# A change to a kernel

A Trainium2 kernel in Tile. Each change is traced through the code before it is run; then its result is given, and at the end why.

## The inputs

From the reference program:

~~~python
D_MODEL = 2048
BATCH = 1
SEQ = 512
DEPTH = 2
CHUNK = 64
Q_BLOCK = 128
ROPE_THETA = 500000.0
NORM_EPS = 1e-6
NEG_INF = -1e30
PLE_DIM = 256
HEAD_DIM = 128
A_HEADS = 6
A_Q_RANK = 384
A_KV_RANK = 256
A_NOPE = 128
A_ROPE = 64
A_V = 128
A_WIDTH = A_HEADS * A_V
B_HEADS = 5
B_WIDTH = B_HEADS * HEAD_DIM
IDX_HEADS = 8
IDX_DIM = 64
TOPK_MAX = 256
C_HEADS = 5
C_QK = 64
C_V = 128
C_WIDTH = C_HEADS * C_V
D_MIX = A_WIDTH + B_WIDTH + C_WIDTH
IN_SPLITS = (A_Q_RANK, A_KV_RANK, A_ROPE, A_WIDTH,
             B_WIDTH, B_WIDTH, B_WIDTH, IDX_HEADS * IDX_DIM, IDX_DIM, IDX_HEADS, B_WIDTH,
             C_HEADS * 2 * C_QK, C_HEADS * 2 * C_QK, C_WIDTH, C_WIDTH)
D_IN = sum(IN_SPLITS)
kernel_name = "hybrid_mla_dsa_diff_streaming_block"
_drawn_inputs = setup_inputs
def setup_inputs(seed: int = 0) -> dict:
    key = jax.random.key(seed)
    ks = jax.random.split(key, 20)
    f32 = jnp.float32
    nrm = lambda k, shape, sc: jax.random.normal(k, shape, f32) * sc
    x = nrm(ks[0], (BATCH, SEQ, D_MODEL), 1.0)
    p = nrm(ks[1], (DEPTH, BATCH, SEQ, PLE_DIM), 1.0)
    start = jax.random.randint(ks[2], (BATCH, 1), 0, 64, dtype=jnp.int32) * CHUNK
    positions = (start + jnp.arange(SEQ, dtype=jnp.int32)[None, :]).astype(jnp.int32)
    return {
        "x": x,
        "p": p,
        "positions": positions,
        "w_in": nrm(ks[3], (DEPTH, D_MODEL, D_IN), D_MODEL ** -0.5),
        "w_uq": nrm(ks[4], (DEPTH, A_Q_RANK, A_HEADS * (A_NOPE + A_ROPE)), A_Q_RANK ** -0.5),
        "w_ukv": nrm(ks[5], (DEPTH, A_KV_RANK, A_HEADS * (A_NOPE + A_V)), A_KV_RANK ** -0.5),
        "w_o": nrm(ks[6], (DEPTH, D_MIX, D_MODEL), D_MIX ** -0.5),
        "norm_g": 1.0 + nrm(ks[7], (DEPTH, D_MODEL), 0.02),
        "q_norm_g": 1.0 + nrm(ks[8], (DEPTH, A_Q_RANK), 0.02),
        "kv_norm_g": 1.0 + nrm(ks[9], (DEPTH, A_KV_RANK), 0.02),
        "lam_q1": nrm(ks[10], (DEPTH, C_QK), 0.1),
        "lam_k1": nrm(ks[11], (DEPTH, C_QK), 0.1),
        "lam_q2": nrm(ks[12], (DEPTH, C_QK), 0.1),
        "lam_k2": nrm(ks[13], (DEPTH, C_QK), 0.1),
        "subln_g": 1.0 + nrm(ks[14], (DEPTH, C_V), 0.02),
        "w_ple": nrm(ks[15], (DEPTH, PLE_DIM, D_MODEL), PLE_DIM ** -0.5),
        "w_pg": nrm(ks[16], (DEPTH, D_MODEL, D_MODEL), D_MODEL ** -0.5),
        "final_g": 1.0 + nrm(ks[17], (D_MODEL,), 0.02),
    }
def setup_inputs(seed=0):
    import zlib
    import numpy as np
    out = dict(_drawn_inputs(seed))
    spreads = {}
    factors = {'norm_g': 3.819,
     'q_norm_g': 8.0,
     'kv_norm_g': 8.0,
     'lam_q1': 3.705,
     'lam_k1': 5.165,
     'subln_g': 8.0,
     'final_g': 7.986,
     'lam_q2': 8.0,
     'lam_k2': 3.418}
    for name, (base, spread) in spreads.items():
        noise = np.random.default_rng([zlib.crc32(name.encode()), seed]).standard_normal(out[name].shape)
        drawn = base * np.exp(spread * noise) if base else spread * noise
        out[name] = __import__('jax').numpy.asarray(drawn.astype(out[name].dtype))
    for name, factor in factors.items():
        out[name] = (out[name] * factor).astype(out[name].dtype)
    return out
~~~

## The kernel

This version passes the check below. Parts that the changes do not touch are left out, as marked.

~~~python
import math
from contextlib import ExitStack
import numpy as np
import concourse.bass as bass
import concourse.tile as tile
from concourse import mybir
from concourse.masks import make_identity
from concourse._compat import with_exitstack
F32 = mybir.dt.float32
F32R = mybir.dt.float32r
BF16 = mybir.dt.bfloat16
I32 = mybir.dt.int32
AF = mybir.ActivationFunctionType
ALU = mybir.AluOpType
AX = mybir.AxisListType
PSUM = bass.MemoryType.PSUM
DEPTH, SEQ, D = 2, 512, 2048
KT = D // 128
NB = SEQ // 128
PLE = 256
EPS = 1e-6
NEG = -1e30
TAKEN = -3e38
A_H, B_H, C_H, I_H = 6, 5, 5, 8
SC_A = 192 ** -0.5
SC_B = 128 ** -0.5
SC_C = 64 ** -0.5
LAM_INIT = [0.8 - 0.6 * math.exp(-0.3 * i) for i in range(DEPTH)]
O_CQ, O_CKV, O_KR, O_GA = 0, 384, 640, 704
O_QB = O_GA + 768
O_KB, O_VB = O_QB + 640, O_QB + 1280
O_QI = O_QB + 1920
O_KI = O_QI + 512
O_WI = O_KI + 64
O_GB = O_WI + 8
O_QC = O_GB + 640
O_KC, O_VC, O_GC = O_QC + 640, O_QC + 1280, O_QC + 1920
# ... lines 38 to 45 left out
FREQ, FIRST = rope_order()
PERM_A = np.where(FIRST == 1, FREQ, FREQ + 32)
PERM_B = np.concatenate([np.where(FIRST[:32] == 1, FREQ[:32] // 2, FREQ[:32] // 2 + 16), np.arange(32, 128)])
PERM_C = np.concatenate([np.where(FIRST[:16] == 1, FREQ[:16] // 4, FREQ[:16] // 4 + 8), np.arange(16, 64)])
PERM_C2 = np.concatenate([PERM_C, PERM_C + 64])
SWAP = [i ^ 8 for i in range(32)]
# ... lines 52 to 75 left out
IN_TILES = in_tiles()
IN_GROUPS = [
    [("cq", 0), ("cq", 1), ("cq", 2), ("krki", 0)],
    [("vb", 1)],
    [("ckv", 0), ("ckv", 1), ("qi", 0), ("qi", 1)],
    [("qi", 2), ("qi", 3), ("qc", 0), ("kc", 0)],
    [("vc", 0)],
    [("vc", 1)],
    [("vb", 0)],
    [("qc", 1), ("kc", 1), ("qc", 2), ("kc", 2)],
    [("qc", 3), ("kc", 3), ("qc", 4), ("kc", 4)],
    [("qb", 0), ("kb", 0), ("qb", 1), ("kb", 1)],
    [("qb", 2), ("kb", 2), ("qb", 3), ("kb", 3)],
    [("qb", 4), ("kb", 4), ("ga", 0), ("ga", 1)],
    [("ga", 2), ("ga", 3), ("ga", 4), ("ga", 5)],
    [("gc", 0), ("gc", 1), ("gc", 2), ("gc", 3)],
    [("gc", 4), ("gb", 0), ("gb", 1), ("gb", 2)],
    [("gb", 3), ("gb", 4)],
]
GROUP_COLS = [np.concatenate([IN_TILES[x] for x in g]) for g in IN_GROUPS]
N_SLOTS = 66
N_TMP = 5
SHARE = 0.42
GAP = object()
MIX_ORDER = list(range(0, 6)) + list(range(11, 16)) + list(range(6, 11))
class Stream:
    def __init__(self, shapes):
        self.off, o = [], 0
        for kt, cols in shapes:
            self.off.append((o, kt, cols))
            o += 128 * kt * cols
        self.size = o
S_IN = Stream([(2, len(c)) for c in GROUP_COLS for _ in range(8)])
S_D = Stream([(2, 512) for _ in range(32)])
S_PLE = Stream([(2, 512) for _ in range(4)])
S_UQ = Stream([(kt, 384) for _ in range(3) for kt in (2, 1)])
S_UKV = Stream([(2, 512) for _ in range(3)])
CC_NG, CC_QG, CC_KVG, CC_SUB, CC_FIN = 0, 32, 38, 42, 44
N_CC = 60
def host_arrays(inputs):
    a = {k: np.asarray(v) for k, v in inputs.items()}
    def chunks(w, cols):
        k = w.shape[0] // 128
        x = w[:, cols].reshape(k // 2, 2, 128, len(cols))
        return x.transpose(0, 2, 1, 3).reshape(-1)
# ... lines 121 to 129 left out
    for i in range(DEPTH):
        q, kv = [], []
        for j in range(3):
            h = (2 * j, 2 * j + 1)
            cols = np.concatenate([192 * x + np.arange(128) for x in h] + [192 * x + 128 + PERM_A for x in h])
            x = a["w_uq"][i][:, cols].reshape(3, 128, 384)
            q += [x[:2].transpose(1, 0, 2).reshape(-1), x[2].reshape(-1)]
            cols = np.concatenate([256 * x + np.arange(128) for x in h] + [256 * x + 128 + np.arange(128) for x in h])
            kv.append(a["w_ukv"][i][:, cols].reshape(2, 128, 512).transpose(1, 0, 2).reshape(-1))
        uq.append(np.concatenate(q))
        ukv.append(np.concatenate(kv))
    def col(g):
        return g.reshape(-1, 128).T
# ... lines 143 to 148 left out
    for half in range(2):
# ... lines 150 to 153 left out
    for half in range(2):
# ... lines 155 to 164 left out
def trunk(ctx: ExitStack, tc: tile.TileContext, t, out):
    nc = tc.nc
    PE, ACT, DVE, POOL = nc.tensor, nc.scalar, nc.vector, nc.gpsimd
    const = ctx.enter_context(tc.tile_pool(name="const", bufs=1))
    big = ctx.enter_context(tc.tile_pool(name="big", bufs=N_SLOTS))
    dram = ctx.enter_context(tc.tile_pool(name="dram", bufs=1, space=bass.MemoryType.DRAM))
    wts = ctx.enter_context(tc.tile_pool(name="wts", bufs=3))
    work = ctx.enter_context(tc.tile_pool(name="work", bufs=2))
    small = ctx.enter_context(tc.tile_pool(name="small", bufs=8))
    psum = ctx.enter_context(tc.tile_pool(name="psum", bufs=4, space=PSUM))
    def f32(ap):
        return ap.bitcast(F32)
    def slot(dt=F32):
        return big.tile([128, 512], dt, name="g", tag="g")
    def tmp():
        return work.tile([128, 512], F32, name="t", tag="t", bufs=N_TMP)
    def at():
        return psum.tile([128, 512], F32, name="at", tag="at")
    def pp():
        return psum.tile([128, 512], F32, name="pp", tag="pp")
    def sm(n=1):
        return small.tile([128, 4], F32, name="sm", tag="sm", bufs=24)[:, :n]
    identf = const.tile([128, 128], F32, name="identf")
    make_identity(nc, identf)
    identb = const.tile([128, 128], BF16, name="identb")
    DVE.tensor_copy(identb, identf)
    ones = const.tile([128, 2], F32R, name="ones")
    DVE.tensor_copy(ones, identf[:, 0:1].to_broadcast([128, 2]))
    DVE.tensor_scalar(ones, f32(ones), 0.0, 1.0, op0=ALU.mult, op1=ALU.add)
    maskb = const.tile([128, 64], BF16, name="maskb")
    DVE.memset(maskb, 0.0)
    DVE.memset(maskb[0:64], NEG)
    cc = const.tile([128, N_CC], F32, name="cc")
    nc.sync.dma_start(cc, t["cc"])
    rc = const.tile([128, 8], F32, name="rc")
    nc.sync.dma_start(rc, t["rc"])
    def split_into(hi, lo, src):
        ACT.activation(hi, src, AF.Copy)
        DVE.tensor_tensor(lo, src, f32(hi), op=ALU.subtract)
    def split(src):
        hi, lo = slot(F32R), slot(F32R)
        split_into(hi, lo, src)
        return hi, lo
    acc = const.tile([128, 512], F32, name="acc")
    def add_square(src, first):
        if first:
            ACT.activation(acc, src, AF.Square)
        else:
            s = tmp()
            ACT.activation(s, src, AF.Square)
            POOL.tensor_tensor(acc, acc, s, op=ALU.add)
    def col_sums(parts):
        ps = at()
# ... lines 218 to 220 left out
        return ps[:, 0:2 * NB:2]
    def rsqrt(dst, src, n, size):
        DVE.tensor_scalar(dst[:, :n], src, 1.0 / size, EPS, op0=ALU.mult, op1=ALU.add)
        ACT.activation(dst[:, :n], dst[:, :n], AF.Sqrt)
        DVE.reciprocal(dst[:, :n], dst[:, :n])
    def spread(cols):
        ps = at()
        for b in range(NB):
            PE.transpose(ps[:, 128 * b:128 * b + 128], cols[:, b:b + 1].to_broadcast([128, 128]), identf)
        return ps
    def chunk(name, layer, stream, idx, gcols=None):
        off, kt, cols = stream.off[idx]
        raw = wts.tile([128, 1024], F32, name="wr", tag="wr")[:, :kt * cols]
        src = t[name]
        nc.sync.dma_start(raw, bass.AP(tensor=src.tensor, offset=src.offset + layer * stream.size + off,
                                       ap=[[kt * cols, 128], [1, kt * cols]]))
        res = []
        for k in range(kt):
            r = raw[:, k * cols:(k + 1) * cols]
            hi = wts.tile([128, 512], F32R, name="wh", tag="wh", bufs=4)[:, :cols]
            lo = wts.tile([128, 512], F32R, name="wl", tag="wl", bufs=4)[:, :cols]
            if gcols is None:
                ACT.activation(hi, r, AF.Copy)
                DVE.tensor_tensor(lo, r, f32(hi), op=ALU.subtract)
            else:
                g = gcols[k]
                ACT.activation(hi, r, AF.Copy, scale=g)
                DVE.scalar_tensor_tensor(lo, r, g, f32(hi), op0=ALU.mult, op1=ALU.subtract)
            res.append((hi, lo))
        return res
    def mm3(ps, l, r, start, stop):
        PE.matmul(ps, l[0], r[0], start=start, stop=False)
        PE.matmul(ps, l[0], r[1], start=False, stop=False)
        PE.matmul(ps, l[1], r[0], start=False, stop=stop)
    def mm_us(n):
        return max(0.107, n * 0.000422)
    def cut(x, s):
        return (x[0][:, s], x[1][:, s])
    streams, done = [], set()
# ... lines 260 to 283 left out
    def finish(key):
        while key not in done:
            for s in list(streams):
                s.step()
    def steps(nm, last):
        return [(m, k) for m in range(nm) for k in range(2)] if last else [(m, k) for k in range(2) for m in range(nm)]
    def group_t(name, layer, stream, first, nm, src, gcol=None):
        ps = [pp() for _ in range(nm)]
        for c in range(8):
# ... lines 293 to 299 left out
        yield ps
    def group_tok(name, layer, stream, first, n, src, gcol):
        ps = [pp() for _ in range(NB)]
        for c in range(8):
            g = [cc[:, gcol + 2 * c + k:gcol + 2 * c + k + 1] for k in range(2)]
            w = chunk(name, layer, stream, first + c, g)
            for b, k in steps(NB, c == 7):
                mm3(ps[b][:, :n], cut(src(2 * c + k), slice(128 * b, 128 * b + 128)), w[k],
                    c == 0 and k == 0, c == 7 and k == 1)
            pump(24 * mm_us(n))
            yield c
        yield ps
    hs = {}
    def input_tile(k):
        for j in range(len(hs), min(k + 5, KT)):
            raw = slot()
            nc.sync.dma_start(raw, t["x"][128 * j:128 * j + 128, :])
            hs[j] = split(raw)
            add_square(raw, j == 0)
        return hs[k]
    lam_c = const.tile([128, DEPTH], F32, name="lam_c")
    sub_c = const.tile([128, DEPTH], F32, name="sub_c")
# ... lines 322 to 336 left out
    cosA = const.tile([128, 512], F32, name="cosA")
    sinA = const.tile([128, 512], F32, name="sinA")
    def angles():
        posi = work.tile([128, 512], I32, name="posi", tag="e", bufs=2)
        nc.sync.dma_start(posi, bass.AP(tensor=t["positions"].tensor, offset=t["positions"].offset,
                                        ap=[[0, 128], [1, 512]]))
        ang = slot()
        DVE.tensor_copy(ang, posi)
        DVE.tensor_scalar(ang, ang, rc[:, 0:1], None, op0=ALU.mult)
        magic = 1.5 * 2.0 ** 23
        for r, quarter in ((sinA, 0.0), (cosA, 0.25)):
            n = slot()
            DVE.tensor_scalar(n, ang, 1.0 / (2 * math.pi), quarter, op0=ALU.mult, op1=ALU.add)
            DVE.tensor_scalar(n, n, magic, magic, op0=ALU.add, op1=ALU.subtract)
            DVE.scalar_tensor_tensor(r, n, -6.28125, ang, op0=ALU.mult, op1=ALU.add)
            DVE.scalar_tensor_tensor(r, n, -1.93500518798828125e-3, r, op0=ALU.mult, op1=ALU.add)
            DVE.scalar_tensor_tensor(r, n, -3.0199159819567529e-7, r, op0=ALU.mult, op1=ALU.add)
            if quarter:
                DVE.tensor_scalar(r, r, math.pi / 2, None, op0=ALU.add)
            DVE.tensor_scalar(r, r, 3.1415925, -3.1415925, op0=ALU.min, op1=ALU.max)
            ACT.activation(r, r, AF.Sin)
        DVE.tensor_scalar(sinA, sinA, rc[:, 1:2], None, op0=ALU.mult)
    def table(kind, R):
        m = 2 if kind == "b" else 4
        c = work.tile([128, 512], F32, name="cos", tag="cos", bufs=1)
        s = work.tile([128, 512], F32, name="sin", tag="sin", bufs=1)
        DVE.tensor_scalar(c, cosA, rc[:, m:m + 1], rc[:, m + 1:m + 2], op0=ALU.mult, op1=ALU.add)
        DVE.tensor_tensor(c, c, R, op=ALU.mult)
        DVE.scalar_tensor_tensor(s, sinA, rc[:, m:m + 1], R, op0=ALU.mult, op1=ALU.mult)
        return c, s
    def rope(src, cs, rows=slice(0, 128)):
        a, b = tmp(), tmp()
        DVE.stream_shuffle(b[rows], src[rows], SWAP)
        DVE.tensor_tensor(a[rows], src[rows], cs[0][rows], op=ALU.mult)
        POOL.tensor_tensor(b[rows], b[rows], cs[1][rows], op=ALU.mult)
        POOL.tensor_tensor(a[rows], a[rows], b[rows], op=ALU.add)
        return a
    BO = [128 * (i * (i + 1) // 2) for i in range(NB)]
    KO = [0, 512, 896, 1152]
    def soft(ps, n, scale, e):
        st = sm(4)
        DVE.tensor_reduce(st[:, 0:1], ps[:, :n], op=ALU.max, axis=AX.X)
        DVE.tensor_scalar(st[:, 1:2], st[:, 0:1], -scale, None, op0=ALU.mult)
        ACT.activation(e, ps[:, :n], AF.Exp, bias=st[:, 1:2], scale=scale, accum_out=st[:, 2:3])
        DVE.reciprocal(st[:, 3:4], st[:, 2:3])
        return st[:, 3:4]
    def causal(ps, i):
        PE.matmul(ps[:, 128 * i + 64:128 * i + 128], identb, maskb, start=False, stop=True)
    def attend(probs, v):
        th = work.tile([128, 1280], F32R, name="th", tag="th", bufs=1)
        tl = work.tile([128, 1280], F32R, name="tl", tag="tl", bufs=1)
        for kb in range(NB):
            n = 128 * (NB - kb)
            ps = at()
            for i in range(kb, NB):
                PE.transpose(ps[:, 128 * (i - kb):128 * (i - kb) + 128],
                             probs[:, BO[i] + 128 * kb:BO[i] + 128 * kb + 128], identf)
            split_into(th[:, KO[kb]:KO[kb] + n], tl[:, KO[kb]:KO[kb] + n], ps[:, :n])
            yield 0.107 * (NB - kb)
        yield GAP
        po = at()
        for kb in range(NB):
            s = slice(KO[kb], KO[kb] + 128 * (NB - kb))
            mm3(po[:, 128 * kb:], v(kb), (th[:, s], tl[:, s]), kb == 0, kb == NB - 1)
        attend.po = po
        yield 1.8
    def new_probs():
        return work.tile([128, 1280], F32, name="e", tag="e", bufs=2)
    h = None
    for L in range(DEPTH):
        done.clear()
        streams.clear()
        ng = CC_NG + 16 * L
        rcol = const.tile([128, 4], F32, name=f"rcol{L}")
        R = work.tile([128, 512], F32, name="R", tag="R", bufs=1)
        tabA = (cosA, sinA)
        tab = {}
        z = {}
        get_h = input_tile if L == 0 else h.__getitem__
        def factors():
            rsqrt(rcol, col_sums(split(acc)), 4, D)
            yield
            ACT.activation(R, spread(rcol), AF.Copy)
            tab["c"] = table("c", R)
            yield
        vdram = {k: dram.tile([128, NB, 640], F32, name=k + "_d", tag=k + "_d") for k in ("vb", "vc")}
        odram = {}
        lat, qi, qk = {}, {}, {}
        kr = ki = wi = None
        def rotated(nm, kind):
            return split(rope(z[nm], tab[kind]))
        def take(nm):
            nonlocal kr, ki, wi
            kind, j = nm
            if kind in ("cq", "ckv"):
                zj = slot()
                DVE.tensor_tensor(zj, z[nm], R, op=ALU.mult)
                lat[nm] = zj
            elif kind == "krki":
                kr = (slot(F32R), slot(F32R))
                ki = (slot(F32R), slot(F32R))
                y = tmp()
                DVE.tensor_tensor(y[0:64], z[nm][0:64], R[0:64], op=ALU.mult)
                y1 = rope(y, tabA, slice(0, 64))
                y2 = rope(z[nm], tab["c"], slice(64, 128))
                for dst, src, s in ((kr, y1, slice(0, 64)), (ki, y2, slice(64, 128))):
                    for o in (s, slice(64 - s.start, 128 - s.start)):
                        ACT.activation(dst[0][o], src[s], AF.Copy)
                        DVE.tensor_tensor(dst[1][o], src[s], f32(dst[0][s]), op=ALU.subtract)
            elif kind in ("vb", "vc"):
                c0, n = (0, 384) if j == 0 else (384, 256)
                for b in range(NB):
                    r = tmp()
                    ACT.activation(r[:, :n], z[nm][b][:, :n], AF.Copy, scale=rcol[:, b:b + 1])
                    nc.sync.dma_start(vdram[kind][:, b, c0:c0 + n], r[:, :n])
                if nm == ("vb", 1):
                    wi = const.tile([128, NB, 8], F32, name=f"wi{L}")
                    for b in range(NB):
                        DVE.tensor_scalar(wi[:, b], z[nm][b][:, 256:264], rcol[:, b:b + 1], None, op0=ALU.mult)
            elif kind == "qi":
                qi[j] = rotated(nm, "c")
            elif kind in ("qc", "kc"):
                qk[nm] = rotated(nm, "c")
            elif kind in ("qb", "kb"):
                if "b" not in tab:
                    tab["b"] = table("b", R)
                qk[nm] = rotated(nm, "b")
            else:
                gate(kind, j)
            done.add(nm)
        def value_parts(kind, x):
            raw = slot()
            nc.sync.dma_start(raw.rearrange("p (b d) -> p b d", b=NB), vdram[kind][:, :, 128 * x:128 * x + 128])
            p = split(raw)
            return lambda kb: cut(p, slice(128 * kb, 128 * kb + 128))
        def put_out(m, po):
            o = tmp()
            ACT.activation(o, po, AF.Copy)
            odram[m] = dram.tile([128, 512], F32, name=f"o{m}_d", tag=f"o{m}_d")
            nc.sync.dma_start(odram[m], o)
            done.add(("out", m))
        def latents(kind, n, size):
            total = slot()
            ACT.activation(total, lat[kind, 0], AF.Square)
            for j in range(1, n):
                s = tmp()
                ACT.activation(s, lat[kind, j], AF.Square)
                DVE.tensor_tensor(total, total, s, op=ALU.add)
            parts = split(total)
            yield GAP
            r = sm(4)
            rsqrt(r, col_sums(parts), 4, size)
            yield 0.9
            yield GAP
            rb = spread(r)
            res = []
            for j in range(n):
                zj = lat[kind, j]
                DVE.tensor_tensor(zj, zj, rb, op=ALU.mult)
                res.append(split(zj))
            lat[kind] = res
            yield 0.5
        def mla():
            yield ("cq", 2)
            yield from latents("cq", 3, 384)
            yield ("krki", 0)
            yield ("ckv", 1)
            yield from latents("ckv", 2, 256)
            yield GAP
            cq, ckv = lat["cq"], lat["ckv"]
            for j in range(3):
                g = [cc[:, CC_QG + 3 * L + k:CC_QG + 3 * L + k + 1] for k in range(3)]
                w = chunk("w_uq", L, S_UQ, 2 * j, g[:2]) + chunk("w_uq", L, S_UQ, 2 * j + 1, g[2:])
                q = []
                for m in range(3):
                    ps = at()
                    for k in range(3):
                        mm3(ps, cut(w[k], slice(128 * m, 128 * m + 128)), cq[k], k == 0, k == 2)
                    q.append(split(ps) if m < 2 else split(rope(ps, tabA)))
                    yield 1.95
                g = [cc[:, CC_KVG + 2 * L + k:CC_KVG + 2 * L + k + 1] for k in range(2)]
                w = chunk("w_ukv", L, S_UKV, j, g)
                kn = []
                for m in range(2):
                    ps = at()
                    for k in range(2):
                        mm3(ps, cut(w[k], slice(128 * m, 128 * m + 128)), ckv[k], k == 0, k == 1)
                    kn.append(split(ps))
                    yield 1.3
                vp = []
                for b2 in range(2):
                    ps = at()
                    for b in range(2):
                        bs = slice(128 * (2 * b2 + b), 128 * (2 * b2 + b) + 128)
                        for k in range(2):
                            mm3(ps[:, 256 * b:256 * b + 256], cut(ckv[k], bs), cut(w[k], slice(256, 512)),
                                k == 0, k == 1)
                    vp.append(split(ps))
                    yield 1.3
                for x in range(2):
                    probs = new_probs()
                    rs = slice(64 * x, 64 * x + 64)
                    for i in range(NB):
                        n = 128 * (i + 1)
                        ps = at()
                        qs = slice(128 * i, 128 * i + 128)
                        mm3(ps[:, :n], cut(q[x], qs), cut(kn[x], slice(0, n)), True, False)
                        mm3(ps[:, :n], (q[2][0][rs, qs], q[2][1][rs, qs]), (kr[0][rs, :n], kr[1][rs, :n]),
                            False, False)
                        causal(ps, i)
                        e = probs[:, BO[i]:BO[i] + n]
                        r = soft(ps, n, SC_A, e)
                        DVE.tensor_scalar(e, e, r, None, op0=ALU.mult)
                        yield 6 * mm_us(n)
                    yield GAP
                    def v(kb, x=x):
                        o = 256 * (kb % 2) + 128 * x
                        return cut(vp[kb // 2], slice(o, o + 128))
                    yield from attend(probs, v)
                    put_out(2 * j + x, attend.po)
        bias = {}
        def indexer():
            yield ("krki", 0)
            yield ("vb", 1)
            score = {}
            for x in range(I_H):
                if x % 2 == 0:
                    yield ("qi", x // 2)
                    yield GAP
                rs = slice(64 * (x % 2), 64 * (x % 2) + 64)
                for i in range(1, NB):
                    n = 128 * (i + 1)
                    ps = at()
                    qs = slice(128 * i, 128 * i + 128)
                    q = qi[x // 2]
                    mm3(ps[:, :n], (q[0][rs, qs], q[1][rs, qs]), (ki[0][rs, :n], ki[1][rs, :n]), True, True)
                    rl = tmp()
                    ACT.activation(rl[:, :n], ps[:, :n], AF.Relu)
                    if x == 0:
                        score[i] = slot()
                        DVE.tensor_scalar(score[i][:, :n], rl[:, :n], wi[:, i, x:x + 1], None, op0=ALU.mult)
                    else:
                        DVE.scalar_tensor_tensor(score[i][:, :n], rl[:, :n], wi[:, i, x:x + 1], score[i][:, :n],
                                                 op0=ALU.mult, op1=ALU.add)
                    yield 3 * mm_us(n)
            for i in range(1, NB):
                DVE.memset(score[i][0:64, 128 * i + 64:128 * i + 128], NEG)
            for _ in range(16):
                for i in range(1, NB):
                    n = 128 * (i + 1)
                    top = small.tile([128, 8], F32, name="top", tag="top", bufs=6)
                    DVE.max(top, score[i][:, :n])
                    DVE.match_replace(score[i][:, :n], top, score[i][:, :n], TAKEN)
                yield GAP
            for i in range(1, NB):
                n = 128 * (i + 1)
                bias[i] = work.tile([128, 512], BF16, name=f"bias{i}", tag=f"bias{i}", bufs=1)
                DVE.tensor_scalar(bias[i][:, :n], score[i][:, :n], 0.5 * TAKEN, NEG, op0=ALU.is_gt, op1=ALU.mult)
            done.add(("bias", 0))
        csum = const.tile([128, 4 * C_H], F32, name=f"csum{L}")
        def diff():
            for x in range(C_H):
                yield ("kc", x)
                yield ("vc", 0 if x < 3 else 1)
                q, k = qk["qc", x], qk["kc", x]
                v = value_parts("vc", x)
                probs = new_probs()
                for i in range(NB):
# ... lines 605 to 609 left out
                    for c in range(2):
                        rs = slice(64 * c, 64 * c + 64)
                        ps = at()
                        mm3(ps[:, :n], (q[0][rs, qs], q[1][rs, qs]), (k[0][rs, :n], k[1][rs, :n]), True, False)
                        causal(ps, i)
                        rr.append(soft(ps, n, SC_C, (e, e2)[c]))
                    DVE.tensor_scalar(e2, e2, rr[1], lam_c[:, L:L + 1], op0=ALU.mult, op1=ALU.mult)
                    DVE.scalar_tensor_tensor(e, e, rr[0], e2, op0=ALU.mult, op1=ALU.subtract)
                    yield 6 * mm_us(n)
                yield GAP
                yield from attend(probs, v)
                s = tmp()
                ACT.activation(s, attend.po, AF.Square)
# ... lines 623 to 629 left out
        def dsa():
            yield ("bias", 0)
            for x in range(B_H):
                yield ("kb", x)
                yield ("vb", 0 if x < 3 else 1)
                q, k = qk["qb", x], qk["kb", x]
                v = value_parts("vb", x)
                probs = new_probs()
                for i in range(NB):
                    n = 128 * (i + 1)
                    qs = slice(128 * i, 128 * i + 128)
                    ps = at()
                    mm3(ps[:, :n], cut(q, qs), cut(k, slice(0, n)), True, False)
                    if i == 0:
                        causal(ps, i)
                    else:
                        PE.matmul(ps[:, :n], identb, bias[i][:, :n], start=False, stop=True)
                    e = probs[:, BO[i]:BO[i] + n]
                    r = soft(ps, n, SC_B, e)
                    DVE.tensor_scalar(e, e, r, None, op0=ALU.mult)
                    yield 3 * mm_us(n) + n * 0.000422
                yield GAP
                yield from attend(probs, v)
                put_out(6 + x, attend.po)
        def mixers():
            yield from mla()
            yield from diff()
            yield from dsa()
        mixed = {}
        def gate(kind, x):
            m = {"ga": 0, "gb": 6, "gc": 11}[kind] + x
            s = tmp()
            DVE.tensor_tensor(s, z[kind, x], R, op=ALU.mult)
            ACT.activation(s, s, AF.Silu)
            finish(("out", m))
            o = slot()
            nc.sync.dma_start(o, odram[m])
            if kind == "gc":
                finish(("csum", 0))
                rb = spread(csum[:, 4 * x:4 * x + 4])
                DVE.tensor_tensor(o, o, rb, op=ALU.mult)
                DVE.scalar_tensor_tensor(o, o, sub_c[:, L:L + 1], s, op0=ALU.mult, op1=ALU.mult)
            else:
                POOL.tensor_tensor(o, o, s, op=ALU.mult)
            mixed[m] = split(o)
        fac = factors()
        Side(mixers(), SHARE)
        Side(indexer(), SHARE)
        for gi, names in enumerate(IN_GROUPS):
            if names[0][0] in ("vb", "vc"):
                gen = group_tok("w_in", L, S_IN, 8 * gi, len(IN_TILES[names[0]]), get_h, ng)
            else:
# ... lines 682 to 698 left out
        pl = [work.tile([128, 1280], F32R, name="th", tag="th", bufs=1),
              work.tile([128, 1280], F32R, name="tl", tag="tl", bufs=1)]
# ... lines 701 to 725 left out
        mixed = mix = None
# ... lines 727 to 742 left out
    rcol = const.tile([128, 4], F32, name="rcolF")
    rsqrt(rcol, col_sums(split(acc)), 4, D)
    R = work.tile([128, 512], F32, name="R", tag="R", bufs=1)
# ... lines 746 to 749 left out
def kernel(**inputs):
# ... lines 751 to 754 left out
    for name, a in host_arrays(inputs).items():
        arrays[f"in_{name}_dram"] = a
        aps[name] = nc.dram_tensor(f"in_{name}_dram", a.shape, mybir.dt.from_np(a.dtype), kind="ExternalInput").ap()
    out = nc.dram_tensor("out_0_dram", (D, SEQ), F32, kind="ExternalOutput").ap()
    with tile.TileContext(nc) as tc:
# ... lines 760 to 763 left out
~~~

## The check

Each version is built for the chip and then run in the instruction-level simulator with its race detector on. The run must end, and the outputs must be finite and agree with the reference within bounds. A version can fail by a data race, a semaphore race, a deadlock, NaN or inf, wrong values, a read of memory that it has not written, or a refusal by the build. The simulator fills memory that was never written with NaN and refuses most reads of bytes that still belong to an earlier tile. Tile gives a tile its slot at its first write; tiles of one tag take their slots in the order in which the code first writes them, while other ready work may be reordered; a deadlock over slots is found when the kernel is built. The race detector takes semaphore waits and drains, with what follows from them, as order. Queue order serves between TensorE's matmuls and transposes, except in the row-tile case below; on another engine it does not order a compute instruction's write after an earlier compute instruction's read, whatever the distance. It also counts as data races, when nothing orders them, two engines on one PSUM bank and 32-partition quadrant, reads included; two matmuls from different row tiles of one tiling mode into one bank and quadrant; and two Pool instructions in which different Q7 cores both read or both write the same 16 partitions, the cores being counted from each operand's start partition. A wait on an engine's compute instruction covers its earlier compute instructions. Most reads of SBUF or PSUM bytes last written under another tensor's name are refused, padding included.

## Change 1, to the kernel above

~~~diff
--- before.py
+++ after.py
@@ -76,12 +76,12 @@
 IN_TILES = in_tiles()
 IN_GROUPS = [
     [("cq", 0), ("cq", 1), ("cq", 2), ("krki", 0)],
+    [("ckv", 0), ("ckv", 1), ("qi", 0), ("qi", 1)],
     [("vb", 1)],
-    [("ckv", 0), ("ckv", 1), ("qi", 0), ("qi", 1)],
-    [("qi", 2), ("qi", 3), ("qc", 0), ("kc", 0)],
     [("vc", 0)],
     [("vc", 1)],
     [("vb", 0)],
+    [("qi", 2), ("qi", 3), ("qc", 0), ("kc", 0)],
     [("qc", 1), ("kc", 1), ("qc", 2), ("kc", 2)],
     [("qc", 3), ("kc", 3), ("qc", 4), ("kc", 4)],
     [("qb", 0), ("kb", 0), ("qb", 1), ("kb", 1)],
@@ -93,9 +93,10 @@
     [("gb", 3), ("gb", 4)],
 ]
 GROUP_COLS = [np.concatenate([IN_TILES[x] for x in g]) for g in IN_GROUPS]
-N_SLOTS = 66
+N_SLOTS = 59
+N_RAW = 8
 N_TMP = 5
-SHARE = 0.42
+SHARE = 0.55
 GAP = object()
 MIX_ORDER = list(range(0, 6)) + list(range(11, 16)) + list(range(6, 11))
 class Stream:
@@ -109,7 +110,7 @@
 S_D = Stream([(2, 512) for _ in range(32)])
 S_PLE = Stream([(2, 512) for _ in range(4)])
 S_UQ = Stream([(kt, 384) for _ in range(3) for kt in (2, 1)])
-S_UKV = Stream([(2, 512) for _ in range(3)])
+S_UKV = Stream([(2, n) for _ in range(3) for n in (384, 128)])
 CC_NG, CC_QG, CC_KVG, CC_SUB, CC_FIN = 0, 32, 38, 42, 44
 N_CC = 60
 def host_arrays(inputs):
@@ -134,8 +135,8 @@
             cols = np.concatenate([192 * x + np.arange(128) for x in h] + [192 * x + 128 + PERM_A for x in h])
             x = a["w_uq"][i][:, cols].reshape(3, 128, 384)
             q += [x[:2].transpose(1, 0, 2).reshape(-1), x[2].reshape(-1)]
-            cols = np.concatenate([256 * x + np.arange(128) for x in h] + [256 * x + 128 + np.arange(128) for x in h])
-            kv.append(a["w_ukv"][i][:, cols].reshape(2, 128, 512).transpose(1, 0, 2).reshape(-1))
+            cols = np.concatenate([256 * h[0] + np.arange(128)] + [256 * x + 128 + np.arange(128) for x in h])
+            kv += [chunks(a["w_ukv"][i], cols), chunks(a["w_ukv"][i], 256 * h[1] + np.arange(128))]
         uq.append(np.concatenate(q))
         ukv.append(np.concatenate(kv))
     def col(g):
@@ -178,12 +179,16 @@
         return big.tile([128, 512], dt, name="g", tag="g")
     def tmp():
         return work.tile([128, 512], F32, name="t", tag="t", bufs=N_TMP)
+    def raw_slot(dt=F32):
+        return big.tile([128, 512], dt, name="z", tag="z", bufs=N_RAW)
+    def fetched():
+        return work.tile([128, 512], F32, name="v", tag="v", bufs=2)
     def at():
         return psum.tile([128, 512], F32, name="at", tag="at")
     def pp():
         return psum.tile([128, 512], F32, name="pp", tag="pp")
     def sm(n=1):
-        return small.tile([128, 4], F32, name="sm", tag="sm", bufs=24)[:, :n]
+        return small.tile([128, 4], F32, name="sm", tag="sm", bufs=16)[:, :n]
     identf = const.tile([128, 128], F32, name="identf")
     make_identity(nc, identf)
     identb = const.tile([128, 128], BF16, name="identb")
@@ -201,6 +206,27 @@
     def split_into(hi, lo, src):
         ACT.activation(hi, src, AF.Copy)
         DVE.tensor_tensor(lo, src, f32(hi), op=ALU.subtract)
+    TOP, LOW = slice(0, 64), slice(64, 128)
+    def stack(y):
+        res = []
+        for a, b in ((TOP, LOW), (LOW, TOP)):
+            o = slot(F32R)
+            ACT.activation(o[a], y[a], AF.Copy)
+            DVE.tensor_tensor(o[b], y[a], f32(o[a]), op=ALU.subtract)
+            res.append(o)
+        return res
+    def twice(y, half, lo=None):
+        a, b = (TOP, LOW) if half == 0 else (LOW, TOP)
+        hi = slot(F32R)
+        ACT.activation(hi[a], y[a], AF.Copy)
+        ACT.activation(hi[b], y[a], AF.Copy)
+        both = lo is None
+        if both:
+            lo = slot(F32R)
+        DVE.tensor_tensor(lo[a], y[a], f32(hi[a]), op=ALU.subtract)
+        if both:
+            DVE.tensor_tensor(lo[b], y[a], f32(hi[a]), op=ALU.subtract)
+        return hi, lo
     def split(src):
         hi, lo = slot(F32R), slot(F32R)
         split_into(hi, lo, src)
@@ -252,6 +278,10 @@
         PE.matmul(ps, l[0], r[0], start=start, stop=False)
         PE.matmul(ps, l[0], r[1], start=False, stop=False)
         PE.matmul(ps, l[1], r[0], start=False, stop=stop)
+    def mm2(ps, q, qs, hi, lo, n, half, start, stop):
+        a = TOP if half == 0 else LOW
+        PE.matmul(ps, q[:, qs], hi[:, :n], start=start, stop=False)
+        PE.matmul(ps, q[a, qs], lo[a, :n], start=False, stop=stop)
     def mm_us(n):
         return max(0.107, n * 0.000422)
     def cut(x, s):
@@ -311,11 +341,16 @@
         yield ps
     hs = {}
     def input_tile(k):
-        for j in range(len(hs), min(k + 5, KT)):
-            raw = slot()
-            nc.sync.dma_start(raw, t["x"][128 * j:128 * j + 128, :])
-            hs[j] = split(raw)
-            add_square(raw, j == 0)
+        while len(hs) < min(k + 4, KT):
+            j = len(hs)
+            tag = ("e", "th", "tl")[j // 2 % 3]
+            raw = work.tile([128, 1280], F32, name="x", tag=tag, bufs=1)
+            nc.sync.dma_start(raw[:, :1024].rearrange("p (k n) -> p k n", k=2),
+                              t["x"][128 * j:128 * j + 256, :].rearrange("(k p) n -> p k n", k=2))
+            for i in range(2):
+                hs[j + i] = split(raw[:, 512 * i:512 * i + 512])
+            for i in range(2):
+                add_square(raw[:, 512 * i:512 * i + 512], j + i == 0)
         return hs[k]
     lam_c = const.tile([128, DEPTH], F32, name="lam_c")
     sub_c = const.tile([128, DEPTH], F32, name="sub_c")
@@ -337,7 +372,7 @@
     cosA = const.tile([128, 512], F32, name="cosA")
     sinA = const.tile([128, 512], F32, name="sinA")
     def angles():
-        posi = work.tile([128, 512], I32, name="posi", tag="e", bufs=2)
+        posi = work.tile([128, 512], I32, name="posi", tag="e", bufs=1)
         nc.sync.dma_start(posi, bass.AP(tensor=t["positions"].tensor, offset=t["positions"].offset,
                                         ap=[[0, 128], [1, 512]]))
         ang = slot()
@@ -364,10 +399,10 @@
         DVE.tensor_tensor(c, c, R, op=ALU.mult)
         DVE.scalar_tensor_tensor(s, sinA, rc[:, m:m + 1], R, op0=ALU.mult, op1=ALU.mult)
         return c, s
-    def rope(src, cs, rows=slice(0, 128)):
+    def rope(src, cs, rows=slice(0, 128), eng=POOL):
         a, b = tmp(), tmp()
         DVE.stream_shuffle(b[rows], src[rows], SWAP)
-        DVE.tensor_tensor(a[rows], src[rows], cs[0][rows], op=ALU.mult)
+        eng.tensor_tensor(a[rows], src[rows], cs[0][rows], op=ALU.mult)
         POOL.tensor_tensor(b[rows], b[rows], cs[1][rows], op=ALU.mult)
         POOL.tensor_tensor(a[rows], a[rows], b[rows], op=ALU.add)
         return a
@@ -401,7 +436,7 @@
         attend.po = po
         yield 1.8
     def new_probs():
-        return work.tile([128, 1280], F32, name="e", tag="e", bufs=2)
+        return work.tile([128, 1280], F32, name="e", tag="e", bufs=1)
     h = None
     for L in range(DEPTH):
         done.clear()
@@ -421,67 +456,49 @@
             yield
         vdram = {k: dram.tile([128, NB, 640], F32, name=k + "_d", tag=k + "_d") for k in ("vb", "vc")}
         odram = {}
-        lat, qi, qk = {}, {}, {}
-        kr = ki = wi = None
-        def rotated(nm, kind):
-            return split(rope(z[nm], tab[kind]))
+        raw = {}
+        keys = {}
+        wi = None
         def take(nm):
-            nonlocal kr, ki, wi
+            nonlocal wi
             kind, j = nm
-            if kind in ("cq", "ckv"):
-                zj = slot()
-                DVE.tensor_tensor(zj, z[nm], R, op=ALU.mult)
-                lat[nm] = zj
-            elif kind == "krki":
-                kr = (slot(F32R), slot(F32R))
-                ki = (slot(F32R), slot(F32R))
-                y = tmp()
-                DVE.tensor_tensor(y[0:64], z[nm][0:64], R[0:64], op=ALU.mult)
-                y1 = rope(y, tabA, slice(0, 64))
-                y2 = rope(z[nm], tab["c"], slice(64, 128))
-                for dst, src, s in ((kr, y1, slice(0, 64)), (ki, y2, slice(64, 128))):
-                    for o in (s, slice(64 - s.start, 128 - s.start)):
-                        ACT.activation(dst[0][o], src[s], AF.Copy)
-                        DVE.tensor_tensor(dst[1][o], src[s], f32(dst[0][s]), op=ALU.subtract)
-            elif kind in ("vb", "vc"):
+            if kind in ("vb", "vc"):
                 c0, n = (0, 384) if j == 0 else (384, 256)
                 for b in range(NB):
                     r = tmp()
                     ACT.activation(r[:, :n], z[nm][b][:, :n], AF.Copy, scale=rcol[:, b:b + 1])
-                    nc.sync.dma_start(vdram[kind][:, b, c0:c0 + n], r[:, :n])
+                    nc.gpsimd.dma_start(vdram[kind][:, b, c0:c0 + n], r[:, :n])
                 if nm == ("vb", 1):
                     wi = const.tile([128, NB, 8], F32, name=f"wi{L}")
                     for b in range(NB):
                         DVE.tensor_scalar(wi[:, b], z[nm][b][:, 256:264], rcol[:, b:b + 1], None, op0=ALU.mult)
-            elif kind == "qi":
-                qi[j] = rotated(nm, "c")
-            elif kind in ("qc", "kc"):
-                qk[nm] = rotated(nm, "c")
-            elif kind in ("qb", "kb"):
-                if "b" not in tab:
-                    tab["b"] = table("b", R)
-                qk[nm] = rotated(nm, "b")
+            elif kind in ("ga", "gb", "gc"):
+                gate(kind, j)
             else:
-                gate(kind, j)
+                raw[nm] = raw_slot()
+                ACT.activation(raw[nm], z[nm], AF.Copy)
             done.add(nm)
         def value_parts(kind, x):
-            raw = slot()
-            nc.sync.dma_start(raw.rearrange("p (b d) -> p b d", b=NB), vdram[kind][:, :, 128 * x:128 * x + 128])
-            p = split(raw)
+            r = fetched()
+            nc.sync.dma_start(r.rearrange("p (b d) -> p b d", b=NB), vdram[kind][:, :, 128 * x:128 * x + 128])
+            p = split(r)
             return lambda kb: cut(p, slice(128 * kb, 128 * kb + 128))
         def put_out(m, po):
             o = tmp()
             ACT.activation(o, po, AF.Copy)
             odram[m] = dram.tile([128, 512], F32, name=f"o{m}_d", tag=f"o{m}_d")
-            nc.sync.dma_start(odram[m], o)
+            nc.gpsimd.dma_start(odram[m], o)
             done.add(("out", m))
-        def latents(kind, n, size):
+        def latents(kind, n, size, res):
+            zs = [raw.pop((kind, j)) for j in range(n)]
             total = slot()
-            ACT.activation(total, lat[kind, 0], AF.Square)
-            for j in range(1, n):
-                s = tmp()
-                ACT.activation(s, lat[kind, j], AF.Square)
-                DVE.tensor_tensor(total, total, s, op=ALU.add)
+            for j in range(n):
+                DVE.tensor_tensor(zs[j], zs[j], R, op=ALU.mult)
+                s = tmp() if j else total
+                ACT.activation(s, zs[j], AF.Square)
+                if j:
+                    POOL.tensor_tensor(total, total, s, op=ALU.add)
+            yield GAP
             parts = split(total)
             yield GAP
             r = sm(4)
@@ -489,21 +506,29 @@
             yield 0.9
             yield GAP
             rb = spread(r)
-            res = []
             for j in range(n):
-                zj = lat[kind, j]
-                DVE.tensor_tensor(zj, zj, rb, op=ALU.mult)
-                res.append(split(zj))
-            lat[kind] = res
+                DVE.tensor_tensor(zs[j], zs[j], rb, op=ALU.mult)
+                res.append(split(zs[j]))
             yield 0.5
+        def shared_keys():
+            y = raw.pop(("krki", 0))
+            DVE.tensor_tensor(y[TOP], y[TOP], R[TOP], op=ALU.mult)
+            y1 = rope(y, tabA, TOP)
+            keys["r"] = twice(y1, 0)
+            yield GAP
+            y2 = rope(y, tab["c"], LOW)
+            keys["i"] = twice(y2, 1)
+            done.add(("keys", 0))
         def mla():
+            cq, ckv = [], []
             yield ("cq", 2)
-            yield from latents("cq", 3, 384)
+            yield from latents("cq", 3, 384, cq)
             yield ("krki", 0)
+            yield from shared_keys()
             yield ("ckv", 1)
-            yield from latents("ckv", 2, 256)
+            yield from latents("ckv", 2, 256, ckv)
             yield GAP
-            cq, ckv = lat["cq"], lat["ckv"]
+            kr = keys["r"]
             for j in range(3):
                 g = [cc[:, CC_QG + 3 * L + k:CC_QG + 3 * L + k + 1] for k in range(3)]
                 w = chunk("w_uq", L, S_UQ, 2 * j, g[:2]) + chunk("w_uq", L, S_UQ, 2 * j + 1, g[2:])
@@ -512,64 +537,65 @@
                     ps = at()
                     for k in range(3):
                         mm3(ps, cut(w[k], slice(128 * m, 128 * m + 128)), cq[k], k == 0, k == 2)
-                    q.append(split(ps) if m < 2 else split(rope(ps, tabA)))
+                    q.append(split(ps) if m < 2 else stack(rope(ps, tabA, eng=DVE)))
                     yield 1.95
                 g = [cc[:, CC_KVG + 2 * L + k:CC_KVG + 2 * L + k + 1] for k in range(2)]
-                w = chunk("w_ukv", L, S_UKV, j, g)
-                kn = []
-                for m in range(2):
+                def nope_key(w):
                     ps = at()
                     for k in range(2):
-                        mm3(ps, cut(w[k], slice(128 * m, 128 * m + 128)), ckv[k], k == 0, k == 1)
-                    kn.append(split(ps))
-                    yield 1.3
+                        mm3(ps, cut(w[k], slice(0, 128)), ckv[k], k == 0, k == 1)
+                    return split(ps)
+                w = chunk("w_ukv", L, S_UKV, 2 * j, g)
+                kn = nope_key(w)
+                yield 1.3
                 vp = []
                 for b2 in range(2):
                     ps = at()
                     for b in range(2):
                         bs = slice(128 * (2 * b2 + b), 128 * (2 * b2 + b) + 128)
                         for k in range(2):
-                            mm3(ps[:, 256 * b:256 * b + 256], cut(ckv[k], bs), cut(w[k], slice(256, 512)),
+                            mm3(ps[:, 256 * b:256 * b + 256], cut(ckv[k], bs), cut(w[k], slice(128, 384)),
                                 k == 0, k == 1)
                     vp.append(split(ps))
                     yield 1.3
                 for x in range(2):
+                    if x:
+                        kn = nope_key(chunk("w_ukv", L, S_UKV, 2 * j + 1, g))
+                        yield 1.3
+                    yield GAP
                     probs = new_probs()
-                    rs = slice(64 * x, 64 * x + 64)
                     for i in range(NB):
                         n = 128 * (i + 1)
                         ps = at()
                         qs = slice(128 * i, 128 * i + 128)
-                        mm3(ps[:, :n], cut(q[x], qs), cut(kn[x], slice(0, n)), True, False)
-                        mm3(ps[:, :n], (q[2][0][rs, qs], q[2][1][rs, qs]), (kr[0][rs, :n], kr[1][rs, :n]),
-                            False, False)
+                        mm3(ps[:, :n], cut(q[x], qs), cut(kn, slice(0, n)), True, False)
+                        mm2(ps[:, :n], q[2][x], qs, kr[0], kr[1], n, x, False, False)
                         causal(ps, i)
                         e = probs[:, BO[i]:BO[i] + n]
                         r = soft(ps, n, SC_A, e)
                         DVE.tensor_scalar(e, e, r, None, op0=ALU.mult)
-                        yield 6 * mm_us(n)
+                        yield 5 * mm_us(n)
                     yield GAP
                     def v(kb, x=x):
                         o = 256 * (kb % 2) + 128 * x
                         return cut(vp[kb // 2], slice(o, o + 128))
                     yield from attend(probs, v)
                     put_out(2 * j + x, attend.po)
-        bias = {}
+        bias, score = {}, {}
         def indexer():
-            yield ("krki", 0)
             yield ("vb", 1)
-            score = {}
+            yield ("keys", 0)
+            ki = keys["i"]
             for x in range(I_H):
                 if x % 2 == 0:
                     yield ("qi", x // 2)
+                    q = stack(rope(raw.pop(("qi", x // 2)), tab["c"]))
                     yield GAP
-                rs = slice(64 * (x % 2), 64 * (x % 2) + 64)
                 for i in range(1, NB):
                     n = 128 * (i + 1)
                     ps = at()
                     qs = slice(128 * i, 128 * i + 128)
-                    q = qi[x // 2]
-                    mm3(ps[:, :n], (q[0][rs, qs], q[1][rs, qs]), (ki[0][rs, :n], ki[1][rs, :n]), True, True)
+                    mm2(ps[:, :n], q[x % 2], qs, ki[0], ki[1], n, x % 2, True, True)
                     rl = tmp()
                     ACT.activation(rl[:, :n], ps[:, :n], AF.Relu)
                     if x == 0:
@@ -578,19 +604,23 @@
                     else:
                         DVE.scalar_tensor_tensor(score[i][:, :n], rl[:, :n], wi[:, i, x:x + 1], score[i][:, :n],
                                                  op0=ALU.mult, op1=ALU.add)
-                    yield 3 * mm_us(n)
+                    yield 2 * mm_us(n)
+            done.add(("score", 0))
+        def choose():
+            yield ("score", 0)
             for i in range(1, NB):
                 DVE.memset(score[i][0:64, 128 * i + 64:128 * i + 128], NEG)
             for _ in range(16):
                 for i in range(1, NB):
                     n = 128 * (i + 1)
-                    top = small.tile([128, 8], F32, name="top", tag="top", bufs=6)
+                    top = small.tile([128, 8], F32, name="top", tag="top", bufs=4)
                     DVE.max(top, score[i][:, :n])
                     DVE.match_replace(score[i][:, :n], top, score[i][:, :n], TAKEN)
                 yield GAP
+            allowed = work.tile([128, 1152], BF16, name="bias", tag="bias", bufs=1)
             for i in range(1, NB):
                 n = 128 * (i + 1)
-                bias[i] = work.tile([128, 512], BF16, name=f"bias{i}", tag=f"bias{i}", bufs=1)
+                bias[i] = allowed[:, BO[i] - 128:BO[i] - 128 + n]
                 DVE.tensor_scalar(bias[i][:, :n], score[i][:, :n], 0.5 * TAKEN, NEG, op0=ALU.is_gt, op1=ALU.mult)
             done.add(("bias", 0))
         csum = const.tile([128, 4 * C_H], F32, name=f"csum{L}")
@@ -598,8 +628,12 @@
             for x in range(C_H):
                 yield ("kc", x)
                 yield ("vc", 0 if x < 3 else 1)
-                q, k = qk["qc", x], qk["kc", x]
+                q = stack(rope(raw.pop(("qc", x)), tab["c"]))
+                y = rope(raw.pop(("kc", x)), tab["c"])
+                kl = slot(F32R)
+                k = [twice(y, c, kl)[0] for c in range(2)]
                 v = value_parts("vc", x)
+                yield GAP
                 probs = new_probs()
                 for i in range(NB):
                     n = 128 * (i + 1)
@@ -608,14 +642,13 @@
                     e2 = tmp()[:, :n]
                     rr = []
                     for c in range(2):
-                        rs = slice(64 * c, 64 * c + 64)
                         ps = at()
-                        mm3(ps[:, :n], (q[0][rs, qs], q[1][rs, qs]), (k[0][rs, :n], k[1][rs, :n]), True, False)
+                        mm2(ps[:, :n], q[c], qs, k[c], kl, n, c, True, False)
                         causal(ps, i)
                         rr.append(soft(ps, n, SC_C, (e, e2)[c]))
                     DVE.tensor_scalar(e2, e2, rr[1], lam_c[:, L:L + 1], op0=ALU.mult, op1=ALU.mult)
                     DVE.scalar_tensor_tensor(e, e, rr[0], e2, op0=ALU.mult, op1=ALU.subtract)
-                    yield 6 * mm_us(n)
+                    yield 4 * mm_us(n)
                 yield GAP
                 yield from attend(probs, v)
                 s = tmp()
@@ -632,8 +665,12 @@
             for x in range(B_H):
                 yield ("kb", x)
                 yield ("vb", 0 if x < 3 else 1)
-                q, k = qk["qb", x], qk["kb", x]
+                if x == 0:
+                    tab["b"] = table("b", R)
+                q = split(rope(raw.pop(("qb", x)), tab["b"]))
+                k = split(rope(raw.pop(("kb", x)), tab["b"]))
                 v = value_parts("vb", x)
+                yield GAP
                 probs = new_probs()
                 for i in range(NB):
                     n = 128 * (i + 1)
@@ -653,6 +690,7 @@
                 put_out(6 + x, attend.po)
         def mixers():
             yield from mla()
+            yield from indexer()
             yield from diff()
             yield from dsa()
         mixed = {}
@@ -662,7 +700,7 @@
             DVE.tensor_tensor(s, z[kind, x], R, op=ALU.mult)
             ACT.activation(s, s, AF.Silu)
             finish(("out", m))
-            o = slot()
+            o = fetched()
             nc.sync.dma_start(o, odram[m])
             if kind == "gc":
                 finish(("csum", 0))
@@ -671,10 +709,12 @@
                 DVE.scalar_tensor_tensor(o, o, sub_c[:, L:L + 1], s, op0=ALU.mult, op1=ALU.mult)
             else:
                 POOL.tensor_tensor(o, o, s, op=ALU.mult)
-            mixed[m] = split(o)
+            hi, lo = (raw_slot if m in (9, 10) else slot)(F32R), (raw_slot if m in (8, 9, 10) else slot)(F32R)
+            split_into(hi, lo, o)
+            mixed[m] = (hi, lo)
         fac = factors()
         Side(mixers(), SHARE)
-        Side(indexer(), SHARE)
+        Side(choose(), SHARE)
         for gi, names in enumerate(IN_GROUPS):
             if names[0][0] in ("vb", "vc"):
                 gen = group_tok("w_in", L, S_IN, 8 * gi, len(IN_TILES[names[0]]), get_h, ng)
@@ -756,7 +796,7 @@
         arrays[f"in_{name}_dram"] = a
         aps[name] = nc.dram_tensor(f"in_{name}_dram", a.shape, mybir.dt.from_np(a.dtype), kind="ExternalInput").ap()
     out = nc.dram_tensor("out_0_dram", (D, SEQ), F32, kind="ExternalOutput").ap()
-    with tile.TileContext(nc) as tc:
+    with tile.TileContext(nc, schedule_with_timeline_sim=True) as tc:
         trunk(tc, aps, out)
     r = _run(nc, [arrays], core_ids=[0])
     return np.ascontiguousarray(r.results[0]["out_0_dram"].T).reshape(1, SEQ, D)
~~~

### Trace

1. The hunks, in the diff's order.
   - `IN_GROUPS`: ckv/qi moves to index 1, vb1 to 2, and qi2/qi3/qc0/kc0 to 6.
   - Constants: `N_SLOTS` 59, new tag "z" with 8 slots, `SHARE` 0.55.
   - `S_UKV` and host packing: each 512-column piece becomes 384 + 128 columns.
   - New helpers `raw_slot`, `fetched` (tag "v", 2), `stack`, `twice`, `mm2`; "sm" goes 24 to 16.
   - `input_tile`: two x tiles per DMA, in tags e/th/tl; "e" drops to one buffer (`posi`, `new_probs`).
   - `rope`: the first product is on Pool unless `eng=DVE`.
   - `take` copies raw PSUM results to "z"; rotations move into the streams; value and output stores go to the gpsimd queue.
   - `latents`, `shared_keys`, `mla`, `indexer`, `choose`, `diff`, `dsa`: reordered streams, `mm2` for 64-row products, one packed `bias` tile.
   - `gate`: o comes from "v"; five mixed tiles come from "z". The context gets `schedule_with_timeline_sim=True`.

2. Host packing. `chunks` on a 256-row weight gives (1,128,2,cols), which `chunk` reads as `[[kt * cols, 128], [1, kt * cols]]`. Columns are key of h0, then values of h0 and h1, then in the second piece key of h1. `slice(0, 128)` takes the key, `slice(128, 384)` the values, and index `2 * j + 1` the other key. Sizes per layer are 3·256·(384+128) = 393216, as before.

3. Does `mm2` compute all three products? `stack` writes o[0] with hi of the top rows on top and their lo below; o[1] mirrors it. `twice` puts the same hi in both halves. The 128-row matmul is therefore qhi·khi + qlo·khi, and `q[a, qs]` against `lo[a, :n]` adds qhi·klo.
   - MLA: `twice(y1, 0)` fills both halves of lo, which x=1 reads.
   - Indexer: `twice(y2, 1)` takes the low rows and fills both halves.
   - Diff: the two `twice` calls fill `kl[TOP]` and `kl[LOW]`.
   No half is read unwritten, and the dropped lo·lo term is the one `mm3` drops too.

4. Are the operands legal? `DVE.tensor_tensor(o[b], y[a], f32(o[a]))` has both inputs starting in one quadrant; only the output moves by 64. The Pool product in `rope` must not see PSUM. Its sources are raw tiles in SBUF, and the MLA call on `ps` passes `eng=DVE`. That DVE product has one PSUM input.

5. Do row tiles collide in a bank? One `ps` receives full-array matmuls and 64-row ones from one half only, since `half` is fixed per `ps`. No two row tiles of one mode meet there.

6. Pool cores. `rope(y, tab["c"], LOW)` starts at partition 64, so cores 0–3 read those rows of the table; the later full-width qi rope reads them with cores 4–7. Can the two be unordered, now that the first product does not wait for the shuffle? After the LOW rope, ACT and DVE in `twice` wait on Pool. The qi rope's `a` takes a "t" slot after all the MLA's, so it waits on readers that come after those. Wait order therefore separates them. Slots written by the LOW rope pass through the intervening ACT, DVE or DMA uses. The TOP rope uses the same cores as a full-width one.

7. Input tiles. The trips start at j = 0, 2, 4, 6 … 14 with tags e, th, tl, e … th; k=0 fetches 0 and 2, k=1 fetches 4, k=3 fetches 6. The limit `min(k + 4, KT)` keeps hs[k] present. Each raw tile's last readers (split, square) are emitted before its tag's next tile. The SBUF view `p (k n) -> p k n` steps within a row; the regrouping of partitions is on the DRAM side.

8. "g" slots in the MLA: h 32, cq 6, ckv 4, both keys 4 = 46. With q 4+2 it is 52, kn 54, vp 58. The second `kn` is allocated after the first one's last read. 58 ≤ 59.

9. "g" slots at the gates: h 32 plus 27 mixed is exactly 59, the other five being in "z". A dsa head holds q, k, v = 6. After gc4, 32+22 = 54, so an unfinished head would make 60. By the printed costs MLA is about 72 µs, indexer 8, diff 26, dsa 26. At 0.55, the groups from index 2 to 11 offer roughly 190 µs, with 80 pumps against roughly 60 GAPs. Dsa should finish near index 12, two groups before gc4. `pump` and `step` are left out, so this is an estimate.

10. "z" slots: after index 1 at most 4+4 = 8. At index 6, qi0 and qi1 may remain, so 6. At index 7 the four new tiles need the indexer to have consumed qi tiles, which requires MLA to be done: about 80 µs by the end of index 7 against about 101 offered. At index 8 one diff head must be gone, and at index 9 three. The estimate leaves margin each time. The five mixed tiles come after every raw tile is popped.

11. The output phase is left out. With 59 live there it must need no extra "g" slot while all mixed tiles live; the printed lines do not show it.

12. Other slots. "cos"/"sin" have one buffer; table b is made in dsa at x=0, after the last table-c rope, all in one stream. "v" has two: `gate` holds one across `finish(("csum", 0))`, and `value_parts` uses one briefly. "e" is now used by one stream only. Weight tiles: the GAP added in the MLA's head loop comes after `nope_key` and `vp`, where no weight tile is still needed.

13. Stream keys: ("keys",0) is set in `shared_keys`, ("score",0) at the indexer's end, ("bias",0) in `choose`. The waits run in one direction, so no cycle appears. qb precedes kb, and qc precedes kc, in each group, so every `raw.pop` finds its tile. `bias` pieces are 0–256, 256–640 and 640–1152 of 1152 columns.

14. Space per partition: big +2048, e −5120, v +4096, bias 3072→2304 = −768, with small reductions in sm and top. The total does not grow. PSUM stays at 4+4 banks.

15. DRAM stores on the gpsimd queue are neither transposes nor casts. They write DRAM tiles whose later loads depend on them through Tile's semaphores, not through queue order.

16. Weighing. Arithmetic, first writes, partitions and Pool order hold. The riskiest point is slot pacing: the exact 59 with an unseen output phase, and "z" at index 7. The riskiest new access is `lo[a, :n]` at half 1, which `twice`'s second subtraction (or the second call on `kl`) closes. The forecast is a pass, with a slot deadlock as the main alternative.

Verdict before the run: it passes the check (chance of passing: 73 in 100).

### Result

The version passed the check.

## Why change 1 passed

A near version was refused by the build:

~~~text
ValueError: Not enough space for pool "work" with 43 kb per partition, max_allocated=0 in MemoryType.SB. There was 40.0625 kb per partition left
  Pool allocated at kernel.py:172
  line 786, in kernel: trunk(tc, aps, out)
~~~

From that version to this one (the hunks that bear on the fault; 11 others are left out):

~~~diff
--- before.py
+++ after.py
@@ -94,7 +94,8 @@
 ]
 GROUP_COLS = [np.concatenate([IN_TILES[x] for x in g]) for g in IN_GROUPS]
-N_SLOTS = 66
+N_SLOTS = 59
+N_RAW = 8
 N_TMP = 5
-SHARE = 0.42
+SHARE = 0.55
 GAP = object()
 MIX_ORDER = list(range(0, 6)) + list(range(11, 16)) + list(range(6, 11))
@@ -179,4 +180,6 @@
     def tmp():
         return work.tile([128, 512], F32, name="t", tag="t", bufs=N_TMP)
+    def raw_slot(dt=F32):
+        return big.tile([128, 512], dt, name="z", tag="z", bufs=N_RAW)
     def fetched():
         return work.tile([128, 512], F32, name="v", tag="v", bufs=2)
@@ -186,5 +189,5 @@
         return psum.tile([128, 512], F32, name="pp", tag="pp")
     def sm(n=1):
-        return small.tile([128, 4], F32, name="sm", tag="sm", bufs=24)[:, :n]
+        return small.tile([128, 4], F32, name="sm", tag="sm", bufs=16)[:, :n]
     identf = const.tile([128, 128], F32, name="identf")
     make_identity(nc, identf)
@@ -341,5 +344,6 @@
         while len(hs) < min(k + 4, KT):
             j = len(hs)
-            raw = work.tile([128, 1280], F32, name="e", tag="e", bufs=2)
+            tag = ("e", "th", "tl")[j // 2 % 3]
+            raw = work.tile([128, 1280], F32, name="x", tag=tag, bufs=1)
             nc.sync.dma_start(raw[:, :1024].rearrange("p (k n) -> p k n", k=2),
                               t["x"][128 * j:128 * j + 256, :].rearrange("(k p) n -> p k n", k=2))
@@ -369,5 +373,5 @@
     sinA = const.tile([128, 512], F32, name="sinA")
     def angles():
-        posi = work.tile([128, 512], I32, name="posi", tag="e", bufs=2)
+        posi = work.tile([128, 512], I32, name="posi", tag="e", bufs=1)
         nc.sync.dma_start(posi, bass.AP(tensor=t["positions"].tensor, offset=t["positions"].offset,
                                         ap=[[0, 128], [1, 512]]))
@@ -433,5 +437,5 @@
         yield 1.8
     def new_probs():
-        return work.tile([128, 1280], F32, name="e", tag="e", bufs=2)
+        return work.tile([128, 1280], F32, name="e", tag="e", bufs=1)
     h = None
     for L in range(DEPTH):
@@ -604,11 +614,12 @@
                 for i in range(1, NB):
                     n = 128 * (i + 1)
-                    top = small.tile([128, 8], F32, name="top", tag="top", bufs=6)
+                    top = small.tile([128, 8], F32, name="top", tag="top", bufs=4)
                     DVE.max(top, score[i][:, :n])
                     DVE.match_replace(score[i][:, :n], top, score[i][:, :n], TAKEN)
                 yield GAP
+            allowed = work.tile([128, 1152], BF16, name="bias", tag="bias", bufs=1)
             for i in range(1, NB):
                 n = 128 * (i + 1)
-                bias[i] = work.tile([128, 512], BF16, name=f"bias{i}", tag=f"bias{i}", bufs=1)
+                bias[i] = allowed[:, BO[i] - 128:BO[i] - 128 + n]
                 DVE.tensor_scalar(bias[i][:, :n], score[i][:, :n], 0.5 * TAKEN, NEG, op0=ALU.is_gt, op1=ALU.mult)
             done.add(("bias", 0))
~~~

The place where it could most easily have broken is the SBUF total. The near version already has `fetched` (tag "v", two buffers) but keeps `tag="e", bufs=2` and three `bias{i}` tiles. Per partition its printed work tags are t 10240, v 4096, e 10240, th and tl 10240, cos and sin 4096, R 2048 and bias 3072. That is 44032 bytes, the message's 43 kb exactly, against 40.0625 left.

This version sets `bufs=1` for "e" in `new_probs`, `posi` and `input_tile`, and packs the biases into `work.tile([128, 1152], BF16` at 2304 bytes. Work becomes 38144 bytes, 37.25 KiB. Tags "g" and "z" take 59 + 8 = 67 slots against 66, so `big` grows 2 KiB and about 38.06 KiB is left, printed `const` and `wts` being unchanged. That leaves 832 bytes. With tiles padded to 32 bytes, the printed `small` tags need 640; at the old 24 and 6 buffers they would need 960 (not run). The rule is the message's.

One "e" buffer suffices because each x tile and `posi` is read for the last time before the next "e" tile is first written, and `new_probs` is called only inside `mixers`, where each probs tile is read by its `attend` before the next one is made. `choose` stays separate and uses neither. The slot pacing is held by the passing run alone, since `pump` and `step` are left out.

On a chip. No chip run of this version is shown, and a pass in the simulator leaves that open.

The trace in hindsight. Step 14 touches the deciding limit, but only as differences. Recounted, they give +2048 − 5120 + 4096 − 768 = +256 bytes, and −320 in `small` with 32-byte padding, so −64; "The total does not grow" holds by that margin, which the step did not form.

Step 12 is false in "'e' is now used by one stream only": `posi` and the x tiles of `input_tile` share that tag, and `new_probs` was already called only from `mixers` before the change.

Steps 9 and 10 rested on an estimate over left-out `pump` and `step`, and step 11 on a left-out output phase. The pass settles for this run that 59 "g" and 8 "z" slots bring no deadlock.

To carry over. When a change adds a pool tag to a nearly full SBUF, add every tag's padded bytes times buffers against the space left, and for a tag cut to one buffer list all its users, prologue code included.
